# A change to a kernel

A Trainium2 kernel in Tile. Each change is traced through the code before it is run; then its result is given, and at the end why.

## The inputs

From the reference program:

~~~python
D_MODEL = 1024
BATCH = 1
SEQ = 1024
DEPTH = 1
MIX_WIDTH = D_MODEL
SB_WIDTH = MIX_WIDTH // 2
SB_HEAD_DIM = 64
SB_HEADS = SB_WIDTH // SB_HEAD_DIM
HG_WIDTH = MIX_WIDTH - SB_WIDTH
HG_HEAD_DIM = 128
HG_HEADS = HG_WIDTH // HG_HEAD_DIM
D_FF = 2816
Q_BLOCK = 128
HG_CHUNK = 64
EPS = 1e-6
IN_WIDTHS = (SB_WIDTH, SB_WIDTH, SB_WIDTH, HG_WIDTH, HG_WIDTH, HG_WIDTH, HG_WIDTH)
IN_COLS = sum(IN_WIDTHS)
IN_SPLITS = tuple(int(s) for s in np.cumsum(IN_WIDTHS)[:-1])
kernel_name = "hybrid_stickbreak_hgrn2_macaron"
_drawn_inputs = setup_inputs
def setup_inputs(seed: int = 0) -> dict:
    key = jax.random.key(seed)
    ks = jax.random.split(key, 20)
    f32 = jnp.float32
    def normal(k, shape, scale):
        return jax.random.normal(k, shape, f32) * scale
    def gain(k, shape):
        return 1.0 + 0.02 * jax.random.normal(k, shape, f32)
    return {
        "x": jax.random.normal(ks[0], (BATCH, SEQ, D_MODEL), f32),
        "ffn1_norm": gain(ks[1], (DEPTH, D_MODEL)),
        "ffn1_w_gate": normal(ks[2], (DEPTH, D_MODEL, D_FF), D_MODEL ** -0.5),
        "ffn1_w_up": normal(ks[3], (DEPTH, D_MODEL, D_FF), D_MODEL ** -0.5),
        "ffn1_w_down": normal(ks[4], (DEPTH, D_FF, D_MODEL), D_FF ** -0.5),
        "mix_norm": gain(ks[5], (DEPTH, D_MODEL)),
        "w_in": normal(ks[6], (DEPTH, D_MODEL, IN_COLS), D_MODEL ** -0.5),
        "sb_out_norm": gain(ks[7], (DEPTH, SB_WIDTH)),
        "hg_lower_bound_logits": normal(ks[8], (DEPTH + 1, HG_WIDTH), 0.1),
        "hg_out_norm": gain(ks[9], (DEPTH, HG_WIDTH)),
        "w_out": normal(ks[10], (DEPTH, MIX_WIDTH, D_MODEL), MIX_WIDTH ** -0.5),
        "ffn2_norm": gain(ks[11], (DEPTH, D_MODEL)),
        "ffn2_w_gate": normal(ks[12], (DEPTH, D_MODEL, D_FF), D_MODEL ** -0.5),
        "ffn2_w_up": normal(ks[13], (DEPTH, D_MODEL, D_FF), D_MODEL ** -0.5),
        "ffn2_w_down": normal(ks[14], (DEPTH, D_FF, D_MODEL), D_FF ** -0.5),
        "final_norm": gain(ks[15], (D_MODEL,)),
    }
def setup_inputs(seed=0):
    import zlib
    import numpy as np
    out = dict(_drawn_inputs(seed))
    spreads = {}
    factors = {'ffn1_norm': 5.615,
     'mix_norm': 3.328,
     'sb_out_norm': 5.211,
     'hg_lower_bound_logits': 8.0,
     'hg_out_norm': 8.0,
     'ffn2_norm': 8.0,
     'final_norm': 2.863}
    for name, (base, spread) in spreads.items():
        noise = np.random.default_rng([zlib.crc32(name.encode()), seed]).standard_normal(out[name].shape)
        drawn = base * np.exp(spread * noise) if base else spread * noise
        out[name] = __import__('jax').numpy.asarray(drawn.astype(out[name].dtype))
    for name, factor in factors.items():
        out[name] = (out[name] * factor).astype(out[name].dtype)
    return out
~~~

## The kernel

This version passes the check below.

~~~python
from contextlib import ExitStack, nullcontext
import concourse.bass as bass
from concourse import mybir
from concourse.masks import make_identity
from concourse._compat import with_exitstack
F32 = mybir.dt.float32
F32R = mybir.dt.float32r
BF16 = mybir.dt.bfloat16
U8 = mybir.dt.uint8
AF = mybir.ActivationFunctionType
ALU = mybir.AluOpType
P = 128
T = 1024
D = 1024
DFF = 2816
HALF = 512
NKC = D // P
NF = DFF // P
EPS = 1e-6
NEG = -1e30
@with_exitstack
def hybrid_layer(ctx: ExitStack, tc, xT, gains, wg1, wu1, wd1, w_in, lbl, w_out, wg2, wu2, wd2, outT):
    nc = tc.nc
    const = ctx.enter_context(tc.tile_pool(name="const", bufs=1))
    xp = ctx.enter_context(tc.tile_pool(name="xp", bufs=18))
    hp = ctx.enter_context(tc.tile_pool(name="hp", bufs=16))
    nrm = ctx.enter_context(tc.tile_pool(name="nrm", bufs=1))
    dram = ctx.enter_context(tc.tile_pool(name="spill", bufs=1, space=bass.MemoryType.DRAM))
    psn = ctx.enter_context(tc.tile_pool(name="psn", bufs=1, space=bass.MemoryType.PSUM))
    def halves(hf):
        return slice(hf * HALF, (hf + 1) * HALF)
    x = {}
    def load_x(src, hf, c):
        t = xp.tile([P, HALF], F32, tag="x", name=f"x_{c}_{hf}")
        nc.sync.dma_start(t, src)
        x[c, hf] = t
    gn = const.tile([P, 40], F32, name="gn")
    nc.scalar.dma_start(gn, gains)
    lb_in = const.tile([P, 2, 4], F32, name="lb_in")
    nc.scalar.dma_start(lb_in, lbl)
    eps = const.tile([P, 1], F32, name="eps")
    nc.vector.memset(eps, EPS)
    over_d = const.tile([P, 1], F32, name="over_d")
    nc.vector.memset(over_d, 1.0 / D)
    over_hg = const.tile([P, 1], F32, name="over_hg")
    nc.vector.memset(over_hg, 1.0 / 128)
    over_sb = const.tile([P, 2], F32, name="over_sb")
    nc.vector.memset(over_sb, 0.0)
    nc.vector.memset(over_sb[0:64, 0:1], 1.0 / 64)
    nc.vector.memset(over_sb[64:128, 1:2], 1.0 / 64)
    ident = const.tile([P, P], F32, name="ident")
    make_identity(nc, ident)
    ident_b = const.tile([P, P], BF16, name="ident_b")
    negm = const.tile([P, P], BF16, name="negm")
    masks = {m: const.tile([P, 64], U8, name=f"mask{m}") for m in (1, 2, 4, 8, 16)}
    lb = const.tile([P, 4], F32, name="lb")
    omlb = const.tile([P, 4], F32, name="omlb")
    def mixer_constants():
        nc.gpsimd.tensor_copy(ident_b, ident)
        nc.gpsimd.memset(negm, NEG)
        nc.gpsimd.affine_select(out=negm, in_=negm, pattern=[[-1, P]], compare_op=ALU.is_ge, fill=0.0,
                                base=0, channel_multiplier=1)
        with tc.tile_pool(name="mtmp", bufs=1) as mp:
            for m, mask in masks.items():
                t = mp.tile([P, 64], F32, tag="mtmp", name="mtmp")
                pat = [P // (2 * m), m]
                nc.gpsimd.memset(t, 1.0)
                nc.gpsimd.affine_select(out=t, in_=t, pattern=[[-2 * m, pat[0]], [0, m]],
                                        compare_op=ALU.is_ge, fill=0.0, base=-m, channel_multiplier=1)
                nc.gpsimd.affine_select(out=t, in_=t, pattern=[[2 * m, pat[0]], [0, m]],
                                        compare_op=ALU.is_ge, fill=0.0, base=2 * m - 1, channel_multiplier=-1)
                nc.gpsimd.tensor_copy(mask, t)
            lmax = mp.tile([P, 4], F32, name="lmax")
            lexp = mp.tile([P, 2, 4], F32, name="lexp")
            nc.vector.tensor_tensor(lmax, lb_in[:, 0], lb_in[:, 1], op=ALU.max)
            for r in range(2):
                nc.vector.tensor_tensor(lexp[:, r], lb_in[:, r], lmax, op=ALU.subtract)
            nc.scalar.activation(lexp, lexp, AF.Exp)
            nc.vector.tensor_tensor(lmax, lexp[:, 0], lexp[:, 1], op=ALU.add)
            nc.vector.reciprocal(lmax, lmax)
            nc.vector.tensor_tensor(lb, lexp[:, 0], lmax, op=ALU.mult)
            nc.vector.tensor_scalar(omlb, lb, -1.0, 1.0, op0=ALU.mult, op1=ALU.add)
    def split(dH, dL, src, eng=None):
        nc.scalar.copy(dH, src)
        (eng or nc.vector).tensor_tensor(dL, src, dH.bitcast(F32), op=ALU.subtract)
    def mm3(ps, w, a, first, last):
        nc.tensor.matmul(ps, lhsT=w[0], rhs=a[0], start=first, stop=False)
        nc.tensor.matmul(ps, lhsT=w[0], rhs=a[1], start=False, stop=False)
        nc.tensor.matmul(ps, lhsT=w[1], rhs=a[0], start=False, stop=last)
    class Weights:
        def __init__(self, stack, raw, units, width, raws=None):
            self.raw = raws or stack.enter_context(tc.tile_pool(name="raw", bufs=raw))
            self.unit = stack.enter_context(tc.tile_pool(name="unit", bufs=units))
            self.width = width
        def load(self, src):
            r = self.raw.tile([P, self.width], F32, tag="raw", name="raw")
            nc.sync.dma_start(r, src)
            H = self.unit.tile([P, self.width], F32R, tag="uH", name="uH")
            L = self.unit.tile([P, self.width], F32R, tag="uL", name="uL")
            split(H, L, r)
            return H, L
    sq_acc = {}
    def sq_accum(hf, c, eng=None, cols=slice(0, HALF)):
        if c == 0 and cols.start == 0:
            sq_acc[hf] = xp.tile([P, HALF], F32, tag="x", name="acc")
        acc = sq_acc[hf][:, cols]
        if c == 0:
            nc.scalar.activation(acc, x[c, hf][:, cols], AF.Square)
        else:
            s = nrm.tile([P, HALF], F32, tag="sq", name="sq", bufs=2)[:, cols]
            nc.scalar.activation(s, x[c, hf][:, cols], AF.Square)
            (eng or nc.vector).tensor_tensor(acc, acc, s, op=ALU.add)
    last_pe = {}
    def behind(when, k):
        names = [n for at, n in (when or {}).items() if k >= at]
        return tc.issue_after(last_pe[names[-1]]) if names else nullcontext()
    def rms_of(tiles):
        ps = psn.tile([P, HALF], F32, tag="pn", name="pn")
        at = 0
        for sumsq, sel, w in tiles:
            for i in range(sumsq.shape[-1] // P):
                last_pe["rms"] = nc.tensor.matmul(ps[:, at:at + w], lhsT=sumsq[:, i * P:(i + 1) * P], rhs=sel,
                                                  start=True, stop=True).ins
                at += w
        r = nrm.tile([P, 24], F32, tag="rs", name="rs", bufs=2)
        nc.scalar.activation(r[:, :at], ps[:, :at], AF.Sqrt, bias=eps)
        nc.vector.reciprocal(r[:, :at], r[:, :at])
        return r[:, :at]
    def spread(r, w):
        ps = psn.tile([P, HALF], F32, tag="pn", name="pr")
        if w == 2:
            R = nrm.tile([P, 4, 2, 64], F32, tag="sq", name="R", bufs=2)
            nc.vector.tensor_copy(R, r.rearrange("p (i w) -> p i w", w=2).unsqueeze(3).broadcast_to([P, 4, 2, 64]))
            R = R.rearrange("p i w d -> p i (w d)")
        for i in range(r.shape[-1] // w):
            src = r[:, i:i + 1].broadcast_to([P, P]) if w == 1 else R[:, i]
            last_pe["spread"] = nc.tensor.transpose(ps[:, i * P:(i + 1) * P], src, ident).ins
        return ps
    def row_rstd(hf, cols=slice(0, HALF)):
        return spread(rms_of([(sq_acc[hf][:, cols], over_d, 1)]), 1)[:, :cols.stop - cols.start]
    h = {}
    def gain_h(hf, c, g0):
        g = gn[:, g0 + c:g0 + c + 1]
        H = hp.tile([P, HALF], F32R, tag="hH", name="hH")
        L = hp.tile([P, HALF], F32R, tag="hL", name="hL")
        nc.scalar.mul(H, x[c, hf], g)
        nc.vector.scalar_tensor_tensor(L, x[c, hf], g, H.bitcast(F32), op0=ALU.mult, op1=ALU.subtract)
        h[c, hf] = (H, L)
    rstd = {}
    def keep_rstd(hf, pool):
        rstd[hf] = pool.tile([P, HALF], F32, tag="rstd", name="rstd", bufs=2)
        nc.scalar.copy(rstd[hf], row_rstd(hf))
    def norm_h(hf, g0, cols=slice(0, HALF), eng=None):
        r = row_rstd(hf, cols)
        yield
        for c in range(NKC):
            if cols.start == 0:
                h[c, hf] = [hp.tile([P, HALF], F32R, tag=n, name=n) for n in ("hH", "hL")]
            t = xp.tile([P, HALF], F32, tag="x", name="hf")[:, cols]
            nc.vector.scalar_tensor_tensor(t, x[c, hf][:, cols], gn[:, g0 + c:g0 + c + 1], r,
                                           op0=ALU.mult, op1=ALU.mult)
            split(h[c, hf][0][:, cols], h[c, hf][1][:, cols], t, eng(c) if eng else None)
    def sqrt_table():
        t = nrm.tile([P, 1], F32, tag="one", name="one")
        nc.scalar.activation(t, eps, AF.Sqrt)
    def ffn(wg, wu, wd, order, prepare, on_x, on_half, pieces, after=None):
        with ExitStack() as st:
            W = Weights(st, 3, 6, 1024)
            ap = st.enter_context(tc.tile_pool(name="ap", bufs=2))
            ps_gu = st.enter_context(tc.tile_pool(name="ps_gu", bufs=2, space=bass.MemoryType.PSUM))
            ps_dn = st.enter_context(tc.tile_pool(name="ps_dn", bufs=3, space=bass.MemoryType.PSUM))
            def gate_up(G, U, hf, when=None):
                ps = ps_gu.tile([P, 2, HALF], F32, tag="gu", name="gu")
                for k in range(NKC):
                    cs = slice(k * P, (k + 1) * P)
                    with behind(when, k):
                        for i, w in enumerate((G, U)):
                            mm3(ps[:, i], (w[0][:, cs], w[1][:, cs]), h[k, hf], k == 0, k == NKC - 1)
                s = ap.tile([P, HALF], F32, tag="silu", name="silu")
                nc.vector.tensor_tensor(s, ps[:, 0], rstd[hf], op=ALU.mult)
                nc.scalar.activation(s, s, AF.Silu)
                a = ap.tile([P, HALF], F32, tag="act", name="act")
                nc.vector.tensor_tensor(a, ps[:, 1], rstd[hf], op=ALU.mult)
                nc.vector.tensor_tensor(a, s, a, op=ALU.mult)
                H = ap.tile([P, HALF], F32R, tag="aH", name="aH", bufs=5)
                L = ap.tile([P, HALF], F32R, tag="aL", name="aL", bufs=5)
                split(H, L, a)
                return H, L
            def down(Ds, As, hf, on_x, cols=slice(0, HALF)):
                for c in range(NKC):
                    ps = ps_dn.tile([P, HALF], F32, tag="dn", name="dn")[:, cols]
                    cs = slice(c * P, (c + 1) * P)
                    for i, (w, a) in enumerate(zip(Ds, As)):
                        mm3(ps, (w[0][:, cs], w[1][:, cs]), (a[0][:, cols], a[1][:, cols]), i == 0, i == len(Ds) - 1)
                    xt = x[c, hf][:, cols]
                    done = nc.vector.scalar_tensor_tensor(xt, ps, 0.5, xt, op0=ALU.mult, op1=ALU.add)
                    if on_x is not None:
                        with tc.issue_after(done.ins):
                            on_x(hf, c, cols)
            for f0 in range(0, NF, 2):
                last = f0 + 2 >= NF
                A = {}
                GU = []
                for f in (f0, f0 + 1):
                    if f == 0:
                        GU.append(prepare(lambda: (W.load(wg[0]), W.load(wu[0])), ap))
                    else:
                        GU.append((W.load(wg[f]), W.load(wu[f])))
                    if not last:
                        for hf in order:
                            A[f, hf] = gate_up(*GU[-1], hf)
                Ds = [W.load(wd[f]) for f in (f0, f0 + 1)]
                if not last:
                    for hf in order:
                        down(Ds, [A[f, hf] for f in (f0, f0 + 1)], hf, None)
                    if f0 == 0 and after is not None:
                        after()
                    continue
                one, two = order
                As = [gate_up(*gu, one) for gu in GU]
                down(Ds, As, one, on_x)
                As = [gate_up(*GU[0], two)]
                for _ in on_half(one, slice(0, HALF)):
                    pass
                As.append(gate_up(*GU[1], two, {3: "rms", 7: "spread"}))
                sqrt_table()
                for cols in pieces:
                    down(Ds, As, two, on_x, cols)
                    for _ in on_half(two, cols):
                        pass
    def first_h(load, pool):
        load_x(xT[0, :, halves(0)], 0, 0)
        G, U = load()
        for hf in range(2):
            for c in range(NKC):
                if hf + c > 0:
                    load_x(xT[c, :, halves(hf)], hf, c)
                gain_h(hf, c, 0)
                sq_accum(hf, c, nc.gpsimd)
            keep_rstd(hf, pool)
        return G, U
    xs = dram.tile([NKC, P, T], F32, name="xs")
    def spill(hf, c, cols):
        sq_accum(hf, c, None, cols)
        nc.sync.dma_start(xs[c, :, hf * HALF + cols.start:hf * HALF + cols.stop], x[c, hf][:, cols])
    def first_norm(hf, cols):
        return norm_h(0, 8, cols, lambda c: nc.gpsimd) if hf == 0 else ()
    ffn(wg1, wu1, wd1, (0, 1), first_h, spill, first_norm, [slice(0, HALF)], mixer_constants)
    QS, KS, VI, QG, FG, GG = 0, 8, 16, 32, 40, 48
    o = {}
    def head_norms(items):
        tiles = []
        for ot, rec, gcol, gate in items:
            s = nrm.tile([P, HALF], F32, tag="sq", name="sqo", bufs=2)
            nc.scalar.activation(s, ot, AF.Square)
            tiles.append((s, over_hg, 1) if rec else (s, over_sb, 2))
        r = rms_of(tiles)
        at = 0
        for (ot, rec, gcol, gate), (_, _, w) in zip(items, tiles):
            ps = spread(r[:, at:at + 4 * w], w)
            at += 4 * w
            nc.vector.scalar_tensor_tensor(ot, ot, gn[:, gcol:gcol + 1], ps, op0=ALU.mult, op1=ALU.mult)
            if gate is not None:
                nc.vector.tensor_tensor(ot, ot, gate, op=ALU.mult)
    with ExitStack() as mix:
        W = Weights(mix, 3, 5, 512)
        psm = mix.enter_context(tc.tile_pool(name="psm", bufs=2, space=bass.MemoryType.PSUM))
        mx = ExitStack()
        mp = mx.enter_context(tc.tile_pool(name="mp", bufs=2))
        def project(unit, when=None):
            ws = [W.load(w_in[unit + i]) for i in range(2)]
            for hf in range(2):
                ps = psm.tile([P, HALF], F32, tag="pj", name="pj")
                for k in range(NKC):
                    cs = slice((k % 4) * P, (k % 4 + 1) * P)
                    with behind(when, k + NKC * hf):
                        mm3(ps, [w[:, cs] for w in ws[k // 4]], h[k, hf], k == 0, k == NKC - 1)
                yield hf, ps
        def project_qk(unit, scale, out, when=None):
            for hf, ps in project(unit, when):
                H = mp.tile([P, HALF], F32R, tag="qkH", name="qkH", bufs=5)
                L = mp.tile([P, HALF], F32R, tag="qkL", name="qkL", bufs=5)
                if scale == 1.0:
                    split(H, L, ps)
                else:
                    nc.scalar.mul(H, ps, scale)
                    nc.vector.scalar_tensor_tensor(L, ps, scale, H.bitcast(F32), op0=ALU.mult, op1=ALU.subtract)
                out.append((H, L))
                yield
        def project_vi(p, vs, vg):
            ws = [W.load(w_in[VI + 4 * p + i]) for i in range(4)]
            for b2 in range(4):
                ps = psm.tile([P, 2, 256], F32, tag="pj", name="pv")
                for i in range(2):
                    b = 2 * b2 + i
                    ts = slice((b % 4) * P, (b % 4 + 1) * P)
                    for k in range(NKC):
                        cs = slice((k % 2) * 256, (k % 2 + 1) * 256)
                        H, L = h[k, b // 4]
                        mm3(ps[:, i], (H[:, ts], L[:, ts]), [w[:, cs] for w in ws[k // 2]], k == 0, k == NKC - 1)
                if b2 % 2 == 0:
                    vs.append([xp.tile([P, 4, P], F32R, tag="x", name=n) for n in ("vH", "vL")])
                half = slice(2 * (b2 % 2), 2 * (b2 % 2) + 2)
                split(vs[-1][0][:, half], vs[-1][1][:, half], ps[:, :, 0:P])
                t = mp.tile([P, 2, P], F32, tag="vg", name="vg", bufs=5)
                nc.scalar.copy(t, ps[:, :, P:256])
                vg += [t[:, 0], t[:, 1]]
                yield
        def stick(q, k, rows, j):
            out = {}
            H, L = q[j // 4]
            qc = slice((j % 4) * P, (j % 4 + 1) * P)
            carry = None
            for kh in range(j // 4, 2):
                b0 = max(j, 4 * kh)
                n = (4 * kh + 4 - b0) * P
                nw = max(n, 256)
                z0 = nw - n
                kc = slice(HALF - nw, HALF)
                kH, kL = k[kh]
                z = psm.tile([P, HALF], F32, tag="z", name="z")
                diag = carry is None
                nc.tensor.matmul(z[:, :nw], lhsT=H[rows, qc], rhs=kH[rows, kc], start=True, stop=False)
                nc.tensor.matmul(z[:, :nw], lhsT=H[rows, qc], rhs=kL[rows, kc], start=False, stop=False)
                nc.tensor.matmul(z[:, :nw], lhsT=L[rows, qc], rhs=kH[rows, kc], start=False, stop=not diag)
                if diag:
                    nc.tensor.matmul(z[:, z0:z0 + P], lhsT=ident_b, rhs=negm, start=False, stop=True)
                rest = mp.tile([P, HALF], F32, tag="rest", name="rest")
                beta = mp.tile([P, HALF], F32, tag="beta", name="beta", bufs=5)
                nc.scalar.activation(rest[:, :n], z[:, z0:nw], AF.Sigmoid, scale=-1.0)
                nc.scalar.activation(beta[:, :n], z[:, z0:nw], AF.Sigmoid)
                nc.vector.tensor_tensor_scan(rest[:, :n], rest[:, :n], rest[:, :n],
                                             1.0 if diag else carry, ALU.mult, ALU.bypass)
                nc.vector.tensor_tensor(beta[:, 1:n], beta[:, 1:n], rest[:, :n - 1], op=ALU.mult)
                if not diag:
                    nc.vector.tensor_tensor(beta[:, 0:1], beta[:, 0:1], carry, op=ALU.mult)
                carry = rest[:, n - 1:n]
                for b in range(b0, 4 * kh + 4):
                    out[b] = beta[:, (b - b0) * P:(b - b0 + 1) * P]
            return out
        def attend(p, q, k, vs, hfs=(0, 1)):
            for hf in hfs:
                ot = xp.tile([P, HALF], F32, tag="x", name="o_sb")
                ov = ot.rearrange("p (q j t) -> p q j t", q=2, j=2)
                for a in range(2):
                    rows = slice(64 * a, 64 * a + 64)
                    po = psm.tile([P, HALF], F32, tag="po", name="po", bufs=1)
                    for qp in (2 * hf, 2 * hf + 1):
                        w0 = stick(q, k, rows, 2 * qp)
                        w1 = stick(q, k, rows, 2 * qp + 1)
                        for m in range(qp, 4):
                            tp = psm.tile([P, HALF], F32, tag="tp", name="tp")
                            H = mp.tile([P, HALF], F32R, tag="wH", name="wH")
                            L = mp.tile([P, HALF], F32R, tag="wL", name="wL")
                            for i in range(2):
                                b = 2 * m + i
                                if b > 2 * qp:
                                    nc.tensor.transpose(tp[:, 256 * i:256 * i + P], w1[b], ident)
                                nc.tensor.transpose(tp[:, 256 * i + P:256 * i + 256], w0[b], ident)
                            lo = P if m == qp else 0
                            if m == qp:
                                nc.gpsimd.memset(H[:, :P].bitcast(F32), 0.0)
                                nc.gpsimd.memset(L[:, :P].bitcast(F32), 0.0)
                            split(H[:, lo:], L[:, lo:], tp[:, lo:])
                            for i in range(2):
                                b = 2 * m + i
                                mm3(po[:, (qp % 2) * 256:(qp % 2) * 256 + 256], [v[:, b % 4] for v in vs[b // 4]],
                                    (H[:, 256 * i:256 * i + 256], L[:, 256 * i:256 * i + 256]),
                                    m == qp and i == 0, m == 3 and i == 1)
                    pv = po.rearrange("p (q j t) -> p q j t", q=2, j=2)
                    nc.scalar.copy(ov[rows, :, 0], pv[rows, :, 1])
                    nc.vector.tensor_copy(ov[rows, :, 1], pv[rows, :, 0])
                o[2 * p, hf] = ot
        def half_tile(tag, **kw):
            return mp.tile([P, HALF], F32, tag=tag, name=tag, **kw)
        def project_silu(unit, tag):
            out = []
            for hf, ps in project(unit):
                s = half_tile("sgm", bufs=1)
                nc.scalar.activation(s, ps, AF.Sigmoid)
                out.append(half_tile(tag))
                nc.vector.tensor_tensor(out[hf], s, ps, op=ALU.mult)
            return out
        def project_fk(p):
            F, K = [], []
            for hf, ps in project(FG + 2 * p):
                s = half_tile("sgm", bufs=1)
                nc.scalar.activation(s, ps, AF.Sigmoid)
                F.append(half_tile("F"))
                K.append(half_tile("K"))
                nc.vector.tensor_scalar(F[hf], s, omlb[:, p:p + 1], lb[:, p:p + 1], op0=ALU.mult, op1=ALU.add)
                nc.vector.tensor_scalar(K[hf], F[hf], -1.0, 1.0, op0=ALU.mult, op1=ALU.add)
            return F, K
        def scan_half(F, K, Q):
            tots = half_tile("tots")
            tot = {1: F}
            at, m = 0, 1
            while m < P:
                n = HALF // (2 * m)
                tot[2 * m] = tots[:, at:at + n]
                at += n
                v = tot[m].rearrange("p (b w) -> p b w", w=2)
                nc.vector.tensor_tensor(tot[2 * m], v[:, :, 0], v[:, :, 1], op=ALU.mult)
                m *= 2
            sc = mp.tile([P, 4, P], F32, tag="sc", name="sc")
            ps = psm.tile([P, 4, P], F32, tag="z", name="sc_ps")
            for i in range(4):
                c = slice(i * P, (i + 1) * P)
                nc.tensor.matmul(ps[:, i], lhsT=K[:, c], rhs=Q[:, c], start=True, stop=True)
            nc.vector.tensor_tensor(sc, ps, ident.unsqueeze(1).broadcast_to([P, 4, P]), op=ALU.mult)
            nc.vector.tensor_tensor(Q, Q, F, op=ALU.mult)
            m = 1
            while m < P:
                nb = P // (2 * m)
                Qv = Q.rearrange("p (c b w m) -> p c b w m", c=4, w=2, m=m)[:, :, :, 0, :]
                sv = sc.rearrange("p c (b w m) -> p c b w m", w=2, m=m)[:, :, :, 0, :]
                ps = psm.tile([P, 4, nb, m], F32, tag="z", name="sc_ps")
                for i in range(4):
                    nc.tensor.matmul(ps[:, i], lhsT=K[:, i * P:(i + 1) * P], rhs=Qv[:, i], start=True, stop=True)
                if m < 32:
                    mask = masks[m].rearrange("p (b m) -> p b m", m=m).unsqueeze(1).broadcast_to([P, 4, nb, m])
                    nc.vector.copy_predicated(sv, mask, ps)
                else:
                    for b in range(nb):
                        rows = slice(2 * m * b + m, 2 * m * b + 2 * m)
                        nc.scalar.copy(sv[rows, :, b], ps[rows, :, b])
                na = HALF // (2 * m)
                tv = tot[m].rearrange("p (b w) -> p b w", w=2)
                qv = Q.rearrange("p (b w m) -> p b w m", w=2, m=m)[:, :, 0, :]
                kv = K.rearrange("p (b w m) -> p b w m", w=2, m=m)[:, :, 1, :]
                nc.vector.tensor_tensor(qv, qv, tv[:, :, 1].unsqueeze(2).broadcast_to([P, na, m]), op=ALU.mult)
                nc.gpsimd.tensor_tensor(kv, kv, tv[:, :, 0].unsqueeze(2).broadcast_to([P, na, m]), op=ALU.mult)
                m *= 2
            return sc, tot[P]
        def out_half(p, hf, K, Q, sc, tot, vg, later):
            kT = mp.tile([P, 4, P], F32, tag="kT", name="kT", bufs=1)
            ps = psm.tile([P, 4, P], F32, tag="tp", name="kT_ps")
            for i in range(4):
                nc.tensor.transpose(ps[:, i], K[:, i * P:(i + 1) * P], ident)
            nc.scalar.copy(kT, ps)
            S = mp.tile([P, 4, P], F32, tag="S", name="S")
            last = 1 if hf == 0 else 0
            ps = psm.tile([P, 4, P], F32, tag="tp", name="kv_ps")
            for i in range(3, last - 1, -1):
                nc.tensor.matmul(ps[:, i], lhsT=kT[:, i], rhs=vg[4 * hf + i], start=True, stop=True)
            before = later
            state = {3: later}
            for i in range(3, last - 1, -1):
                if before is None:
                    nc.vector.tensor_copy(S[:, i], ps[:, i])
                else:
                    nc.vector.scalar_tensor_tensor(S[:, i], before, tot[:, i:i + 1], ps[:, i],
                                                   op0=ALU.mult, op1=ALU.add)
                before = S[:, i]
                state[i - 1] = before
            po = psm.tile([P, 4, P], F32, tag="tp", name="oh_ps")
            for i in range(3, -1, -1):
                s = state[i]
                nc.tensor.matmul(po[:, i], lhsT=vg[4 * hf + i], rhs=sc[:, i], start=True, stop=s is None)
                if s is not None:
                    nc.tensor.matmul(po[:, i], lhsT=s, rhs=Q[:, i * P:(i + 1) * P], start=False, stop=True)
            ot = xp.tile([P, HALF], F32, tag="x", name="o_hg")
            nc.scalar.copy(ot, po)
            o[2 * p + 1, hf] = ot
            return state.get(-1)
        q, k, vs, vg = [], [], [], []
        first = [project_qk(QS, 0.125, q), project_qk(KS, 1.0, k, {0: "rms", 4: "spread"})]
        next(first[0])
        steps = norm_h(1, 8, eng=lambda c: nc.gpsimd if c % 2 else nc.vector)
        next(steps)
        next(first[1])
        list(steps)
        for g in first:
            list(g)
        list(project_vi(0, vs, vg))
        for p in range(4):
            attend(p, q, k, vs)
            if p == 3:
                head_norms([(o[2 * p, hf], False, 24 + p, None) for hf in range(2)])
            F, K = project_fk(p)
            Q = project_silu(QG + 2 * p, "Q")
            scans = {hf: scan_half(F[hf], K[hf], Q[hf]) for hf in (1, 0)}
            gate = project_silu(GG + 2 * p, "F")
            if p < 3:
                q, k, vs_, vg_ = [], [], [], []
                list(project_qk(QS + 2 * p + 2, 0.125, q))
                list(project_qk(KS + 2 * p + 2, 1.0, k))
            state = None
            for hf in (1, 0):
                state = out_half(p, hf, K[hf], Q[hf], *scans[hf], vg, state)
                if p == 3:
                    head_norms([(o[2 * p + 1, hf], True, 28 + p, gate[hf])])
            if p < 3:
                head_norms([(o[2 * p, hf], False, 24 + p, None) for hf in range(2)] +
                           [(o[2 * p + 1, hf], True, 28 + p, gate[hf]) for hf in (1, 0)])
                vs, vg = vs_, vg_
                list(project_vi(p + 1, vs, vg))
        mixed = {}
        def mix_in(c, hf):
            H = hp.tile([P, HALF], F32R, tag="hH", name="mH")
            L = hp.tile([P, HALF], F32R, tag="hL", name="mL")
            split(H, L, o[c, hf])
            mixed[c, hf] = (H, L)
        def project_out(part, c, hf, w):
            ps = psm.tile([P, HALF], F32, tag="pj", name="wo")
            for k in range(4):
                cs = slice(k * P, (k + 1) * P)
                mm3(ps, (w[0][:, cs], w[1][:, cs]), mixed[4 * part + k, hf], k == 0, k == 3)
            nc.vector.tensor_tensor(x[c, hf], ps, x[c, hf], op=ALU.add)
        for c in range(6):
            for hf in (1, 0):
                mix_in(c, hf)
        for hf in (1, 0):
            for c in range(NKC):
                load_x(xs[c, :, halves(hf)], hf, c)
        for c in range(NKC):
            w = W.load(w_out[2 * c])
            for hf in (1, 0):
                project_out(0, c, hf, w)
        for c in range(6, NKC):
            for hf in (1, 0):
                mix_in(c, hf)
        mx.close()
        W2 = Weights(mix, 0, 8, 512, W.raw)
        ws = [W2.load(w_out[2 * c + 1]) for c in range(NKC)]
        for hf in (1, 0):
            for c in range(NKC):
                project_out(1, c, hf, ws[c])
                gain_h(hf, c, 16)
                sq_accum(hf, c)
    def second_rstd(load, pool):
        GU = load()
        for hf in (1, 0):
            keep_rstd(hf, pool)
        return GU
    def finish(hf, cols):
        r = row_rstd(hf, cols)
        yield
        for c in range(NKC):
            xt = x[c, hf][:, cols]
            nc.vector.scalar_tensor_tensor(xt, xt, gn[:, 32 + c:33 + c], r, op0=ALU.mult, op1=ALU.mult)
            nc.sync.dma_start(outT[c, :, hf * HALF + cols.start:hf * HALF + cols.stop], xt)
    ffn(wg2, wu2, wd2, (1, 0), second_rstd,
        lambda hf, c, cols: sq_accum(hf, c, nc.gpsimd if hf == 0 and cols.start == 0 else None, cols), finish,
        [slice(0, 256), slice(256, HALF)])
def kernel(**inputs):
    import numpy as np
    import concourse.bacc as bacc
    import concourse.tile as tile
    from concourse.bass_utils import run_bass_kernel_spmd
    a = {k: np.asarray(v) for k, v in inputs.items()}
    def cols(w):
        n = w.shape[1] // P
        return np.ascontiguousarray(w.reshape(NKC, P, n, P).transpose(2, 1, 0, 3)).reshape(n, P, 1024)
    def half_units(u):
        return np.ascontiguousarray(u.reshape(-1, P, 2, 512).transpose(0, 2, 1, 3)).reshape(-1, P, 512)
    def wide(v, i):
        vi = np.stack([v.reshape(4, 2, P, 4, P), i.reshape(4, 2, P, 4, P)], axis=4)
        return np.ascontiguousarray(vi.transpose(3, 0, 2, 1, 4, 5)).reshape(16, P, 512)
    def vec(v):
        return v.reshape(-1, P).T
    w_in = a["w_in"][0]
    parts = [w_in[:, 512 * i:512 * (i + 1)] for i in range(7)]
    w_out = a["w_out"][0].reshape(2, 4, P, D).transpose(1, 0, 2, 3).reshape(D, D)
    arrays = {
        "in_x_dram": np.ascontiguousarray(a["x"][0][::-1].T).reshape(NKC, P, T),
        "in_gains_dram": np.ascontiguousarray(np.concatenate(
            [vec(a["ffn1_norm"][0]), vec(a["mix_norm"][0]), vec(a["ffn2_norm"][0]), vec(a["sb_out_norm"][0]),
             vec(a["hg_out_norm"][0]), vec(a["final_norm"])], axis=1)),
        "in_wg1_dram": cols(a["ffn1_w_gate"][0]),
        "in_wu1_dram": cols(a["ffn1_w_up"][0]),
        "in_wd1_dram": np.ascontiguousarray(a["ffn1_w_down"][0]).reshape(NF, P, D),
        "in_w_in_dram": np.concatenate([half_units(cols(parts[0])), half_units(cols(parts[1])),
                                        wide(parts[2], parts[5])] + [half_units(cols(parts[i])) for i in (3, 4, 6)]),
        "in_lb_dram": np.ascontiguousarray(a["hg_lower_bound_logits"].reshape(2, 4, P).transpose(2, 0, 1)),
        "in_w_out_dram": half_units(cols(w_out)),
        "in_wg2_dram": cols(a["ffn2_w_gate"][0]),
        "in_wu2_dram": cols(a["ffn2_w_up"][0]),
        "in_wd2_dram": np.ascontiguousarray(a["ffn2_w_down"][0]).reshape(NF, P, D),
    }
    nc = bacc.Bacc("TRN2", target_bir_lowering=False, num_devices=1)
    args = [nc.dram_tensor(k, v.shape, mybir.dt.from_np(v.dtype), kind="ExternalInput").ap()
            for k, v in arrays.items()]
    args.append(nc.dram_tensor("out_0_dram", (NKC, P, T), F32, kind="ExternalOutput").ap())
    with tile.TileContext(nc, schedule_with_timeline_sim=True) as tc:
        hybrid_layer(tc, *args)
    r = run_bass_kernel_spmd(nc, [arrays], core_ids=[0])
    y = r.results[0]["out_0_dram"].reshape(D, T).T[::-1]
    return np.ascontiguousarray(y)[None]
~~~

## The check

Each version is built for the chip and then run in the instruction-level simulator with its race detector on. The run must end, and the outputs must be finite and agree with the reference within bounds. A version can fail by a data race, a semaphore race, a deadlock, NaN or inf, wrong values, a read of memory that it has not written, or a refusal by the build. The simulator fills memory that was never written with NaN and refuses most reads of bytes that still belong to an earlier tile. Tile gives a tile its slot at its first write; tiles of one tag take their slots in the order in which the code first writes them, while other ready work may be reordered; a deadlock over slots is found when the kernel is built.

## Change 1, to the kernel above

~~~diff
--- before.py
+++ after.py
@@ -38,13 +38,11 @@
     nc.scalar.dma_start(gn, gains)
     lb_in = const.tile([P, 2, 4], F32, name="lb_in")
     nc.scalar.dma_start(lb_in, lbl)
-    eps = const.tile([P, 1], F32, name="eps")
+    consts = const.tile([P, 5], F32, name="consts")
+    eps, over_d, over_hg, over_sb = consts[:, 0:1], consts[:, 1:2], consts[:, 2:3], consts[:, 3:5]
     nc.vector.memset(eps, EPS)
-    over_d = const.tile([P, 1], F32, name="over_d")
     nc.vector.memset(over_d, 1.0 / D)
-    over_hg = const.tile([P, 1], F32, name="over_hg")
     nc.vector.memset(over_hg, 1.0 / 128)
-    over_sb = const.tile([P, 2], F32, name="over_sb")
     nc.vector.memset(over_sb, 0.0)
     nc.vector.memset(over_sb[0:64, 0:1], 1.0 / 64)
     nc.vector.memset(over_sb[64:128, 1:2], 1.0 / 64)
@@ -107,7 +105,7 @@
         if c == 0:
             nc.scalar.activation(acc, x[c, hf][:, cols], AF.Square)
         else:
-            s = nrm.tile([P, HALF], F32, tag="sq", name="sq", bufs=2)[:, cols]
+            s = nrm.tile([P, HALF], F32, tag="sq", name="sq", bufs=1)[:, cols]
             nc.scalar.activation(s, x[c, hf][:, cols], AF.Square)
             (eng or nc.vector).tensor_tensor(acc, acc, s, op=ALU.add)
     last_pe = {}
@@ -129,7 +127,7 @@
     def spread(r, w):
         ps = psn.tile([P, HALF], F32, tag="pn", name="pr")
         if w == 2:
-            R = nrm.tile([P, 4, 2, 64], F32, tag="sq", name="R", bufs=2)
+            R = nrm.tile([P, 4, 2, 64], F32, tag="sq", name="R", bufs=1)
             nc.vector.tensor_copy(R, r.rearrange("p (i w) -> p i w", w=2).unsqueeze(3).broadcast_to([P, 4, 2, 64]))
             R = R.rearrange("p i w d -> p i (w d)")
         for i in range(r.shape[-1] // w):
@@ -148,7 +146,7 @@
         h[c, hf] = (H, L)
     rstd = {}
     def keep_rstd(hf, pool):
-        rstd[hf] = pool.tile([P, HALF], F32, tag="rstd", name="rstd", bufs=2)
+        rstd[hf] = pool.tile([P, HALF], F32, tag="c", name="rstd")
         nc.scalar.copy(rstd[hf], row_rstd(hf))
     def norm_h(hf, g0, cols=slice(0, HALF), eng=None):
         r = row_rstd(hf, cols)
@@ -163,35 +161,132 @@
     def sqrt_table():
         t = nrm.tile([P, 1], F32, tag="one", name="one")
         nc.scalar.activation(t, eps, AF.Sqrt)
-    def ffn(wg, wu, wd, order, prepare, on_x, on_half, pieces, after=None):
+    def ffn(wg, wu, wd, order, prepare, on_x, on_half, pieces, g0):
+        one, two = order
         with ExitStack() as st:
-            W = Weights(st, 3, 6, 1024)
-            ap = st.enter_context(tc.tile_pool(name="ap", bufs=2))
-            ps_gu = st.enter_context(tc.tile_pool(name="ps_gu", bufs=2, space=bass.MemoryType.PSUM))
-            ps_dn = st.enter_context(tc.tile_pool(name="ps_dn", bufs=3, space=bass.MemoryType.PSUM))
-            def gate_up(G, U, hf, when=None):
-                ps = ps_gu.tile([P, 2, HALF], F32, tag="gu", name="gu")
-                for k in range(NKC):
-                    cs = slice(k * P, (k + 1) * P)
-                    with behind(when, k):
-                        for i, w in enumerate((G, U)):
-                            mm3(ps[:, i], (w[0][:, cs], w[1][:, cs]), h[k, hf], k == 0, k == NKC - 1)
-                s = ap.tile([P, HALF], F32, tag="silu", name="silu")
-                nc.vector.tensor_tensor(s, ps[:, 0], rstd[hf], op=ALU.mult)
-                nc.scalar.activation(s, s, AF.Silu)
-                a = ap.tile([P, HALF], F32, tag="act", name="act")
-                nc.vector.tensor_tensor(a, ps[:, 1], rstd[hf], op=ALU.mult)
-                nc.vector.tensor_tensor(a, s, a, op=ALU.mult)
-                H = ap.tile([P, HALF], F32R, tag="aH", name="aH", bufs=5)
-                L = ap.tile([P, HALF], F32R, tag="aL", name="aL", bufs=5)
+            hx = st.enter_context(tc.tile_pool(name="hx", bufs=12))
+            raws = st.enter_context(tc.tile_pool(name="raw", bufs=3))
+            unit = st.enter_context(tc.tile_pool(name="unit", bufs=4))
+            ap = st.enter_context(tc.tile_pool(name="ap", bufs=6))
+            acc = st.enter_context(tc.tile_pool(name="acc", bufs=7, space=bass.MemoryType.PSUM))
+            def bank():
+                return acc.tile([P, HALF], F32, tag="acc", name="acc")
+            def vec():
+                return ap.tile([P, HALF], F32, tag="c", name="c")
+            def load(src):
+                r = raws.tile([P, 2 * HALF], F32, tag="raw", name="raw")
+                nc.sync.dma_start(r, src)
+                return r
+            def entry(src, pool=None):
+                p, tH, tL = (hx, "bH", "bL") if pool is hx else (unit, "uH", "uL")
+                H = p.tile([P, HALF], F32R, tag=tH, name=tH)
+                L = p.tile([P, HALF], F32R, tag=tL, name=tL)
+                split(H, L, src)
+                return H, L
+            def cols4(e, k):
+                return [t[:, k % 4 * P:(k % 4 + 1) * P] for t in e]
+            def finish_act(a):
+                H = ap.tile([P, HALF], F32R, tag="aH", name="aH", bufs=4)
+                L = ap.tile([P, HALF], F32R, tag="aL", name="aL", bufs=4)
                 split(H, L, a)
                 return H, L
-            def down(Ds, As, hf, on_x, cols=slice(0, HALF)):
+            B = {}
+            def plain_mm(ps, e, hf, k):
+                mm3(ps, cols4(e[k // 4], k), h[k, hf], k == 0, k == NKC - 1)
+            def plain_out(ps, hf):
+                s = vec()
+                nc.vector.tensor_tensor(s, ps[0], rstd[hf], op=ALU.mult)
+                nc.scalar.activation(s, s, AF.Silu)
+                a = vec()
+                nc.vector.tensor_tensor(a, ps[1], rstd[hf], op=ALU.mult)
+                nc.vector.tensor_tensor(a, s, a, op=ALU.mult)
+                return finish_act(a)
+            def normal(t, c, hf):
+                nc.vector.scalar_tensor_tensor(t, x[c, hf], gn[:, g0 + c:g0 + c + 1], rstd[hf],
+                                               op0=ALU.mult, op1=ALU.mult)
+            def block(name, k, src, eng=None):
+                p, tH, tL = (hx, "bH", "bL") if name in ("11", "21", "22") else (hp, "hH", "hL")
+                B[name, k] = [p.tile([P, HALF], F32R, tag=t, name=t) for t in (tH, tL)]
+                split(*B[name, k], src, eng)
+            raw = {}
+            def blocks_one():
                 for c in range(NKC):
-                    ps = ps_dn.tile([P, HALF], F32, tag="dn", name="dn")[:, cols]
-                    cs = slice(c * P, (c + 1) * P)
-                    for i, (w, a) in enumerate(zip(Ds, As)):
-                        mm3(ps, (w[0][:, cs], w[1][:, cs]), (a[0][:, cols], a[1][:, cols]), i == 0, i == len(Ds) - 1)
+                    name, k = ("11", "21")[c // 4], c % 4
+                    raw[name, k] = hp.tile([P, HALF], F32, tag="hH" if c < 4 else "hL", name="b" + name)
+                    normal(raw[name, k], c, one)
+                    block(name, k, raw[name, k])
+            def blocks_two():
+                def less(o, a, b):
+                    nc.gpsimd.tensor_tensor(o, a, b, op=ALU.subtract)
+                for k in range(4):
+                    b11, b21 = raw["11", k], raw["21", k]
+                    b12, b22 = [xp.tile([P, HALF], F32, tag="x", name=n) for n in ("b12", "b22")]
+                    normal(b12, k, two)
+                    normal(b22, k + 4, two)
+                    less(b11, b12, b11)
+                    block("1", k, b11)
+                    less(b12, b22, b12)
+                    block("22", k, b22)
+                    less(b22, b22, b11)
+                    block("2", k, b22)
+                    block("3", k, b12, nc.gpsimd)
+                    less(b22, b21, b22)
+                    block("4", k, b22, nc.gpsimd)
+            def combine(r0, r1):
+                a11, a12, a21, a22 = r0[:, :HALF], r0[:, HALF:], r1[:, :HALF], r1[:, HALF:]
+                tt = nc.gpsimd.tensor_tensor
+                e = {"11": entry(a11), "12": entry(a12), "22": entry(a22)}
+                tt(a22, a21, a22, op=ALU.add)
+                tt(a21, a11, a21, op=ALU.subtract)
+                tt(a11, a22, a11, op=ALU.subtract)
+                e["s2"] = entry(a11)
+                tt(a12, a12, a11, op=ALU.subtract)
+                e["s3"] = entry(a21)
+                e["s1"] = entry(a22)
+                e["s4"] = entry(a12)
+                return e
+            def seven(r0, r1, done):
+                e = combine(r0, r1)
+                def product(a, b):
+                    ps = bank()
+                    for k in range(4):
+                        mm3(ps, cols4(e[a], k), B[b, k], k == 0, k == 3)
+                    return ps
+                def add(out, a, ps):
+                    nc.vector.tensor_tensor(out, a, ps, op=ALU.add)
+                u2, c11, u3, c21 = [vec() for _ in range(4)]
+                nc.scalar.copy(u2, product("11", "11"))
+                add(c11, u2, product("12", "21"))
+                done((0, one), c11)
+                p4 = product("22", "4")
+                add(u2, u2, product("s2", "2"))
+                add(u3, u2, product("s3", "3"))
+                add(c21, u3, p4)
+                done((1, one), c21)
+                p5 = product("s1", "1")
+                add(u3, u3, p5)
+                done((1, two), u3)
+                add(u2, u2, p5)
+                add(u2, u2, product("s4", "22"))
+                done((0, two), u2)
+            def gate_up(f0):
+                S, As = {}, {}
+                def gate(key, t):
+                    nc.scalar.activation(t, t, AF.Silu)
+                    S[key] = t
+                def up(key, t):
+                    nc.vector.tensor_tensor(t, S[key], t, op=ALU.mult)
+                    As[key] = finish_act(t)
+                seven(load(wg[f0]), load(wg[f0 + 1]), gate)
+                seven(load(wu[f0]), load(wu[f0 + 1]), up)
+                return As
+            def down(Ds, As, hf, chunks, on_x=None, cols=slice(0, HALF), when=None):
+                for c in chunks:
+                    ps = bank()[:, cols]
+                    with behind(when, c):
+                        for i in range(2):
+                            w, a = cols4(Ds[i, c // 4], c), As[i, hf]
+                            mm3(ps, w, (a[0][:, cols], a[1][:, cols]), i == 0, i == 1)
                     xt = x[c, hf][:, cols]
                     done = nc.vector.scalar_tensor_tensor(xt, ps, 0.5, xt, op0=ALU.mult, op1=ALU.add)
                     if on_x is not None:
@@ -199,59 +294,94 @@
                             on_x(hf, c, cols)
             for f0 in range(0, NF, 2):
                 last = f0 + 2 >= NF
-                A = {}
-                GU = []
-                for f in (f0, f0 + 1):
-                    if f == 0:
-                        GU.append(prepare(lambda: (W.load(wg[0]), W.load(wu[0])), ap))
-                    else:
-                        GU.append((W.load(wg[f]), W.load(wu[f])))
-                    if not last:
+                if f0 == 0:
+                    def first_weights(i, u, src):
+                        r = vec()
+                        nc.sync.dma_start(r, src[i][:, u * HALF:(u + 1) * HALF])
+                        return entry(r, hx if i else None)
+                    GU = prepare(first_weights, ap)
+                    As = {}
+                    for hf in order:
+                        if hf == one and prepare is first_h:
+                            ps = {i: (bank(), bank()) for i in range(2)}
+                            for i, ks in ((0, (0, 1)), (1, (0, 1)), (0, (2,)), (1, (2,)), (0, (3,)), (1, (3,)),
+                                          (0, (4,)), (1, (4,)), (0, (5,)), (1, (5,)), (0, (6, 7)), (1, (6, 7))):
+                                for k in ks:
+                                    for m in range(2):
+                                        plain_mm(ps[i][m], GU[i][m], hf, k)
+                            for i in range(2):
+                                As[i, hf] = plain_out(ps[i], hf)
+                        else:
+                            for i in range(2):
+                                ps = (bank(), bank())
+                                for k in range(NKC):
+                                    for m in range(2):
+                                        plain_mm(ps[m], GU[i][m], hf, k)
+                                As[i, hf] = plain_out(ps, hf)
+                        if hf == one:
+                            blocks_one()
+                    blocks_two()
+                else:
+                    As = gate_up(f0)
+                rs = [load(wd[f0 + i]) for i in range(2)]
+                Ds = {(i, u): entry(rs[i][:, u * HALF:(u + 1) * HALF]) for u in range(2) for i in range(2)}
+                if not last:
+                    for u in range(2):
                         for hf in order:
-                            A[f, hf] = gate_up(*GU[-1], hf)
-                Ds = [W.load(wd[f]) for f in (f0, f0 + 1)]
-                if not last:
-                    for hf in order:
-                        down(Ds, [A[f, hf] for f in (f0, f0 + 1)], hf, None)
-                    if f0 == 0 and after is not None:
-                        after()
+                            down(Ds, As, hf, range(4 * u, 4 * u + 4))
                     continue
-                one, two = order
-                As = [gate_up(*gu, one) for gu in GU]
-                down(Ds, As, one, on_x)
-                As = [gate_up(*GU[0], two)]
-                for _ in on_half(one, slice(0, HALF)):
+                sqrt_table()
+                down(Ds, As, one, range(NKC), on_x)
+                steps = on_half(one, slice(0, HALF))
+                when = {2: "rms", 4: "spread"}
+                next(steps)
+                down(Ds, As, two, range(NKC), on_x, pieces[0], when)
+                list(steps)
+                for cols in pieces[1:]:
+                    steps = on_half(two, pieces[0])
+                    next(steps)
+                    down(Ds, As, two, range(NKC), on_x, cols, {3: "rms", 5: "spread"})
+                    list(steps)
+                for _ in on_half(two, pieces[-1]):
                     pass
-                As.append(gate_up(*GU[1], two, {3: "rms", 7: "spread"}))
-                sqrt_table()
-                for cols in pieces:
-                    down(Ds, As, two, on_x, cols)
-                    for _ in on_half(two, cols):
-                        pass
-    def first_h(load, pool):
-        load_x(xT[0, :, halves(0)], 0, 0)
-        G, U = load()
-        for hf in range(2):
-            for c in range(NKC):
-                if hf + c > 0:
-                    load_x(xT[c, :, halves(hf)], hf, c)
-                gain_h(hf, c, 0)
-                sq_accum(hf, c, nc.gpsimd)
-            keep_rstd(hf, pool)
-        return G, U
+    mixer_constants()
+    def first_h(weights, pool):
+        GU = {}
+        def part(u):
+            for i in range(2):
+                for m, src in enumerate((wg1, wu1)):
+                    GU.setdefault((i, m), []).append(weights(i, u, src))
+                if u == 0 and i == 0:
+                    chunk(0, 1)
+        def chunk(hf, c):
+            load_x(xT[c, :, halves(hf)], hf, c)
+            gain_h(hf, c, 0)
+            sq_accum(hf, c, nc.gpsimd)
+        chunk(0, 0)
+        part(0)
+        chunk(0, 2)
+        chunk(0, 3)
+        part(1)
+        for c in range(4, NKC):
+            chunk(0, c)
+        keep_rstd(0, pool)
+        for c in range(NKC):
+            chunk(1, c)
+        keep_rstd(1, pool)
+        return [[GU[i, m] for m in range(2)] for i in range(2)]
     xs = dram.tile([NKC, P, T], F32, name="xs")
     def spill(hf, c, cols):
         sq_accum(hf, c, None, cols)
         nc.sync.dma_start(xs[c, :, hf * HALF + cols.start:hf * HALF + cols.stop], x[c, hf][:, cols])
     def first_norm(hf, cols):
-        return norm_h(0, 8, cols, lambda c: nc.gpsimd) if hf == 0 else ()
-    ffn(wg1, wu1, wd1, (0, 1), first_h, spill, first_norm, [slice(0, HALF)], mixer_constants)
+        return norm_h(0, 8, cols, lambda c: nc.gpsimd if c % 2 else nc.vector) if hf == 0 else ()
+    ffn(wg1, wu1, wd1, (0, 1), first_h, spill, first_norm, [slice(0, HALF)], 0)
     QS, KS, VI, QG, FG, GG = 0, 8, 16, 32, 40, 48
     o = {}
     def head_norms(items):
         tiles = []
         for ot, rec, gcol, gate in items:
-            s = nrm.tile([P, HALF], F32, tag="sq", name="sqo", bufs=2)
+            s = mp.tile([P, HALF], F32, tag="sqo", name="sqo", bufs=1)
             nc.scalar.activation(s, ot, AF.Square)
             tiles.append((s, over_hg, 1) if rec else (s, over_sb, 2))
         r = rms_of(tiles)
@@ -528,8 +658,8 @@
                 project_out(1, c, hf, ws[c])
                 gain_h(hf, c, 16)
                 sq_accum(hf, c)
-    def second_rstd(load, pool):
-        GU = load()
+    def second_h(weights, pool):
+        GU = [[[weights(i, u, src) for u in range(2)] for src in (wg2, wu2)] for i in range(2)]
         for hf in (1, 0):
             keep_rstd(hf, pool)
         return GU
@@ -540,9 +670,9 @@
             xt = x[c, hf][:, cols]
             nc.vector.scalar_tensor_tensor(xt, xt, gn[:, 32 + c:33 + c], r, op0=ALU.mult, op1=ALU.mult)
             nc.sync.dma_start(outT[c, :, hf * HALF + cols.start:hf * HALF + cols.stop], xt)
-    ffn(wg2, wu2, wd2, (1, 0), second_rstd,
+    ffn(wg2, wu2, wd2, (1, 0), second_h,
         lambda hf, c, cols: sq_accum(hf, c, nc.gpsimd if hf == 0 and cols.start == 0 else None, cols), finish,
-        [slice(0, 256), slice(256, HALF)])
+        [slice(0, 256), slice(256, HALF)], 16)
 def kernel(**inputs):
     import numpy as np
     import concourse.bacc as bacc
~~~

### Trace

1. Hunks in order.
- Constants: `eps`, `over_d`, `over_hg`, `over_sb` become column slices of one `[P, 5]` tile.
- `sq_accum`, `spread`: tag "sq" of `nrm` goes from 2 slots to 1.
- `keep_rstd`: `rstd` takes tag "c" of the ffn pool `ap` (6 slots).
- `ffn`: pools `hx` (12 per tag), `raw` (3), `unit` (4 per tag), `ap`, PSUM `acc` (7 banks); a plain first pair, then a seven-product scheme with blocks `B` in `hx` and `hp`.
- The `f0` loop and its tail are reordered; `mixer_constants()` moves ahead of the first `ffn`.
- `first_h` interleaves x chunks and weight units; `second_h` loads the units.
- `head_norms`: `s` moves to `mp`, tag "sqo", 1 slot.

2. Constants. The memsets cover columns 0, 1, 2 and 3:5 on all 128 partitions before the two partial writes to `over_sb`. All operands are fp32, so each starts element-aligned.

3. PSUM in `ffn`: `acc` 7 banks plus `psn` 1 bank make 8. The first pass holds 4 banks. In `seven`, `p4` is held while two more products run and `p5` while one more runs, so at most 3 are held of 7.

4. SBUF in `ffn`, KiB per partition: `xp` 36, `hp` 64, `nrm` about 2.2, `const` about 1.6, `hx` 2 × 12 × 2 = 48, `raw` 12, `unit` 16, `ap` 12 + 16 = 28. The sum is about 208, and the Trainium skill, "SBUF — State Buffer", gives about 208 KiB usable.
In bytes, the large pools make 204 × 1024 = 208896. `nrm` holds 2048 + 2 × 96 + 4 = 2244. `const` holds 160 + 32 + 20 + 512 + 256 + 256 + 320 + 16 + 16 = 1588. Unpadded, the total is 212728, which leaves about 100 bytes.
With each small tile rounded to 32 bytes, `nrm` is 2272 and `const` 1632, a total of 212800, which fits with about 30 to spare. Coarser rounding would not fit. The exact limit and the rounding are not printed, so a refusal for space is possible and not shown.

5. Tag "c" (6 slots). In the first pass: staging `r` tiles, released after `entry`, then `rstd[0]`, `rstd[1]`, and the `s`, `a` pairs. That is 2 + 2 live. The last readers of `rstd` are in `blocks_one` and `blocks_two`. In `gate_up`, the gate's `u2, c11, u3, c21` stay live as `S`, which leaves 2 slots for the up pass. Up writes `u2` (5th) and `c11` (6th). `done((0, one), c11)` multiplies by the gate's `c11` and splits, which frees both before `u3` and `c21` are written. The count closes at 6.

6. Tags "uH"/"uL" (4 slots). `combine` writes 11, 12, 22, s2, then s3. Unit s3 needs a slot from 11, freed by `product("11", "11")`, whose inputs do not depend on s3. Units s1 and s4 follow from 12 and 22, also consumed early. The four `Ds` units fill 4 slots once the products end. In `first_h`, i = 0 takes 4 `unit` slots and i = 1 takes 4 `hx` slots. `blocks_one` adds 8 to `hx`, which makes 12; the "22" blocks need the weight slots, which the plain matmuls of `two` release.

7. Tags "hH"/"hL" (16 slots). After the first pass of `one`, its 8 `h` tiles free, and `raw` takes 4 per tag: 8 + 4 = 12. Blocks 1 to 4 need 16 per tag. Once `h[.., two]` is released, trip k adds 4 tiles and frees its raw tile. At k = 3, 12 blocks plus `b11` make 13 in "hH"; blocks 1, 2, 3 bring it to 16; `b11` was last read by `less(b22, b22, b11)`, so block 4 finds a slot. In "hL", `b21` is last read by `less(b22, b21, b22)`, just before block 4's write. Tag "x" holds 16 x tiles plus `b12`, `b22`, which is 18; the `acc` tiles were released by `keep_rstd`.

8. Arithmetic. With b1 = B12−B11, b3 = B22−B12, b2 = B22−b1, b4 = B21−b2, s1 = a21+a22, s3 = a11−a21, s2 = s1−a11 and s4 = a12−s2: C11 = P1+P2, C21 = u3 + a22(B21−b2), C22 = u3+P5, C12 = u2+P5+s4·B22. These are the Winograd identities with the sign of b4 folded in. The blocks carry `rstd` per token, so the missing later multiply is right.

9. Tail. `next(steps)` is called on `on_half(one, ..)` only, with `one` = 0 in the first ffn, which is the generator. The empty tuple for half 1 is met only by the `for` loop, since `pieces[1:]` is empty there. The names "rms" and "spread" are set by `next` before `behind` reads them.

10. `head_norms` with "sqo" at 1 slot. The call for p < 3 passes 4 items; the first call is at p = 0. The loop writes `s0..s3` with `nc.scalar.activation(s, ot, AF.Square)`, then `rms_of` reads each by matmul into one `ps`. Does `s1` wait on anything that waits on `s1`? It waits for the release of `s0`, whose only readers are the 4 matmuls `lhsT=sumsq[:, i * P:(i + 1) * P]`. Those need `s0`, `over_sb`, and the single "pn" slot, held earlier by the `spread` result of `norm_h(1, 8)`, whose readers do not depend on `s1`. So the order s0, matmuls, s1, matmuls exists, and slots are given at first write with ready work reordered. The constant of the passing code agrees: 4 tiles ran through 2 slots there, so the readers were already hoisted ahead of later writes. No `issue_after` wraps these instructions. The matmuls use `start=True, stop=True` on disjoint columns, so no sum is lost. `R` keeps tag "sq" and is read only by its transposes. `mp` is still open at every call. The mixer gains 2 KiB in `mp` and loses 2 KiB in `nrm`.

11. `issue_after` in the tail of the first ffn. `norm_h` writes new `h` tiles into "hH", free after the last `seven`. Its `t` tiles need "x": 16 x tiles, `sq_acc[0]` released after rms, `sq_acc[1]` live, so 1 slot cycles, and `x[c, 0]` frees as it goes. The down matmuls from c = 2 queue behind rms, which needs only half 0's sums. In the second ffn, `sq_acc[1]` and `sq_acc[0]` make 18. The single "sq" slot alternates Square and add, each add needing only its own `s`.

12. Weighing. No cycle over slots was found, and the algebra matches. The tightest point is SBUF: 212728 to 212800 bytes against about 208 KiB, where a refusal is possible under coarser padding. The riskiest new access is the in-place reuse of `b22` across blocks 22, 2 and 4, closed by `block("22", k, b22)` standing before `less(b22, b22, b11)` on a tracked tile. The version is expected to pass, with refusal for space or a slot deadlock as the remaining risks.

Verdict before the run: it passes the check (chance of passing: 66 in 100).

### Result

The version passed the check.

## Why change 1 passed

A near version deadlocked:

~~~text
DeadlockException: Deadlock detected!
Tile hL_772 (needed by I-774, InstTensorTensor from kernel.py::83) is waiting for a slot of tag 'hL' (without tag= or offset=, a tile's tag is its name) of pool 'hp' (bufs=16); all of that tag's slots are held by b21_537, hL_669, hL_679, hL_683, hL_688, hL_697, hL_707, hL_711, hL_716, hL_725, hL_735, hL_739, hL_744, hL_753, hL_763, hL_767.
Tile acc_1166 (needed by I-1167, InstMatmult from kernel.py::85) is waiting for a slot of tag 'acc' (without tag= or offset=, a tile's tag is its name) of pool 'acc' (bufs=7); all of that tag's slots are held by acc_1035, acc_1051, acc_1106, acc_1120, acc_1139, acc_1152, acc_992.
[cut]
~~~

From that version to this one:

~~~diff
--- before.py
+++ after.py
@@ -231,6 +231,6 @@
                     block("2", k, b22)
                     block("3", k, b12, nc.gpsimd)
-                    less(b21, b21, b22)
-                    block("4", k, b21, nc.gpsimd)
+                    less(b22, b21, b22)
+                    block("4", k, b22, nc.gpsimd)
             def combine(r0, r1):
                 a11, a12, a21, a22 = r0[:, :HALF], r0[:, HALF:], r1[:, :HALF], r1[:, HALF:]
~~~

The tightest place is tag "hL" of `hp` (16 slots) in `blocks_two`. That tag holds the four raw `b21` tiles and the L halves of blocks "1" to "4"; block "22" goes to `hx`. Trip k starts with 4k blocks and 4−k raw tiles, so the last trip (k = 3) starts with 12 + 1 = 13. Blocks "1", "2" and "3" bring it to 16, and block "4" needs a slot that only `b21` can give.

The rule, from the code and the message: a tile gets its slot at its first write, and a held tile frees its slot only after its last access, which for `b21` is a read. `less(b22, b21, b22)` is the last read of `b21` and puts the result in `b22`, a tile of tag "x". So `b21` is released before `block("4", k, b22, nc.gpsimd)` writes its L tile.

In the near version the difference stays in `b21`, and the subtract in `split` reads `b21` while making the first write to the L tile: 17 live tiles for 16 slots. The message shows this: hL_772, needed by the tensor_tensor I-774, waits on slots held by b21_537 and 15 hL tiles (12 + 3). The wait on `acc` likely follows from it, since `product("22", "4")` needs that block. The build found the cycle, so no program was made.

On a chip. No chip run of this version is shown, and a pass in the simulator leaves that open.

The trace in hindsight. Step 7 decided it: "`b21` is last read by `less(b22, b21, b22)`, just before block 4's write", though it gave no count for "hL". Its count of 13 rising to 16 was given for "hH", where it is one too high in code order: `less(b22, b22, b11)` is the last read of `b11` and stands before block "2", so blocks "1" to "3" leave 15 and block "4" makes 16. Step 3 overstated the hold on `p5`: its last read, `add(u2, u2, p5)`, stands before `product("s4", "22")`. Step 9's "only" holds for the first ffn; the second also calls `next(steps)` on `on_half(two, pieces[0])`, which is the generator `finish`. None of these slips changes the verdict. Step 12 named the reuse of `b22` as the riskiest access; the near version shows the slot count in "hL" was the edge that broke, on the two lines that make block "4". Step 4 rested on a limit and padding that are not printed; its sums 208896, 2244, 1588 and 212728 recount, and the pass settles that the pools fit. The pass also settles step 10 (one "sqo" slot for 4 items) and step 5 (6 slots of "c").

To carry over. When a change keeps scratch tiles under the same pool tag as the tiles derived from them, count the live tiles of each tag on the last loop trip. Check that the instruction first writing the final tile does not read a tile whose slot it needs.
